# A change to a kernel

A Trainium2 kernel in Tile. Each change is traced through the code before it is run; then its result is given, and at the end why.

## The inputs

From the reference program:

~~~python
D_MODEL = 1024
BATCH = 1
SEQ = 512
DEPTH = 1
N_META = 16
EPS = 1e-6
ATT_HEADS = 8
ATT_HEAD_DIM = 64
ATT_WIDTH = ATT_HEADS * ATT_HEAD_DIM
Q_BLOCK = 128
HGRN_HEADS = 8
HGRN_K = 128
HGRN_V = 128
HGRN_KEY_WIDTH = HGRN_HEADS * HGRN_K
HGRN_WIDTH = HGRN_HEADS * HGRN_V
HGRN_CHUNK = 64
N_GROUPS = 4
EXPERTS_PER_GROUP = 8
N_EXPERTS = N_GROUPS * EXPERTS_PER_GROUP
TOP_K = 2
EXPERT_FF = 512
MOE_BLOCK = 128
IN_SIZES = (ATT_WIDTH, ATT_WIDTH, ATT_WIDTH, ATT_HEADS, HGRN_KEY_WIDTH, HGRN_KEY_WIDTH, HGRN_WIDTH, HGRN_WIDTH, D_MODEL, D_MODEL)
IN_WIDTH = sum(IN_SIZES)
kernel_name = 'hybrid_fox_hgrn2_hier_moe_block'
_drawn_inputs = setup_inputs
def setup_inputs(seed: int = 0) -> dict:
    key = jax.random.key(seed)
    ks = jax.random.split(key, 18)
    n = jax.random.normal
    f32 = jnp.float32
    return {
        'x': n(ks[0], (BATCH, SEQ, D_MODEL), f32),
        'meta_tokens': n(ks[1], (N_META, D_MODEL), f32),
        'norm_mix_w': 1.0 + 0.02 * n(ks[2], (DEPTH, D_MODEL), f32),
        'w_in': n(ks[3], (DEPTH, D_MODEL, IN_WIDTH), f32) * D_MODEL ** -0.5,
        'attn_forget_b': 3.0 + 0.5 * n(ks[4], (DEPTH, ATT_HEADS), f32),
        'hgrn_lb_logits': 0.1 * n(ks[5], (DEPTH + 1, HGRN_KEY_WIDTH), f32),
        'hgrn_norm_w': 1.0 + 0.02 * n(ks[6], (DEPTH, HGRN_V), f32),
        'w_attn_out': n(ks[7], (DEPTH, ATT_WIDTH, D_MODEL), f32) * ATT_WIDTH ** -0.5,
        'w_hgrn_out': n(ks[8], (DEPTH, HGRN_WIDTH, D_MODEL), f32) * HGRN_WIDTH ** -0.5,
        'w_o': n(ks[9], (DEPTH, D_MODEL, D_MODEL), f32) * D_MODEL ** -0.5,
        'norm_ffn_w': 1.0 + 0.02 * n(ks[10], (DEPTH, D_MODEL), f32),
        'w_router_group': n(ks[11], (DEPTH, D_MODEL, N_GROUPS), f32) * D_MODEL ** -0.5,
        'b_router_group': 0.01 * n(ks[12], (DEPTH, N_GROUPS), f32),
        'w_router_expert': n(ks[13], (DEPTH, D_MODEL, N_EXPERTS), f32) * D_MODEL ** -0.5,
        'b_router_expert': 0.01 * n(ks[14], (DEPTH, N_EXPERTS), f32),
        'w_expert_in': n(ks[15], (DEPTH, N_EXPERTS, D_MODEL, 2 * EXPERT_FF), f32) * D_MODEL ** -0.5,
        'w_expert_out': n(ks[16], (DEPTH, N_EXPERTS, EXPERT_FF, D_MODEL), f32) * EXPERT_FF ** -0.5,
        'norm_final_w': 1.0 + 0.02 * n(ks[17], (D_MODEL,), f32),
    }
def setup_inputs(seed=0):
    import zlib
    import numpy as np
    out = dict(_drawn_inputs(seed))
    spreads = {}
    factors = {'norm_mix_w': 2.969,
     'hgrn_norm_w': 16.431,
     'b_router_group': 26.597,
     'b_router_expert': 27.175,
     'norm_final_w': 8.239,
     'norm_ffn_w': 5.762}
    for name, (base, spread) in spreads.items():
        noise = np.random.default_rng([zlib.crc32(name.encode()), seed]).standard_normal(out[name].shape)
        drawn = base * np.exp(spread * noise) if base else spread * noise
        out[name] = jnp.asarray(drawn.astype(out[name].dtype))
    for name, factor in factors.items():
        out[name] = (out[name] * factor).astype(out[name].dtype)
    return out
~~~

## The kernel

This version passes the check below. Parts that the changes do not touch are left out, as marked.

~~~python
from contextlib import ExitStack
import numpy as np
import concourse.bass as bass
import concourse.tile as tile
from concourse import mybir
F32 = mybir.dt.float32
F32R = mybir.dt.float32r
BF16 = mybir.dt.bfloat16
I32 = mybir.dt.int32
U32 = mybir.dt.uint32
AF = mybir.ActivationFunctionType
ALU = mybir.AluOpType
AX = mybir.AxisListType
PSUM = bass.MemoryType.PSUM
M = 16
S = 512
L = M + S
D = 1024
KD = D // 128
NB = S // 128
EPS = 1e-6
NEG = -1.0e30
FAR = float(np.exp(25.0))
SLOT = 4 * L
SLOTS = 13
STREAM = 5
PIECES = 18
NP = 16
RING = 12
AHEAD = 2
class Stage:
    def __init__(self):
        self.side = []
    def add(self, gen):
        self.side.append(gen)
    def step(self, n=1):
        for _ in range(n):
            if not self.side:
                return
            try:
                next(self.side[0])
            except StopIteration:
                self.side.pop(0)
    def drain(self):
        while self.side:
            self.step()
def hybrid_block(tc, I, out, dbg=None):
    nc = tc.nc
    V, A, G, T = nc.vector, nc.scalar, nc.gpsimd, nc.tensor
    ctx = ExitStack()
    with ctx:
        sb = ctx.enter_context(tc.tile_pool(name="sb", bufs=1))
        ps = ctx.enter_context(tc.tile_pool(name="ps", bufs=1, space=PSUM))
        ctx.enter_context(tc.manual_schedule(engines={mybir.EngineType.SP}))
        def st(shape, dt=F32, tag=None, bufs=1, name=None):
            return sb.tile(shape, dt, tag=tag or name, bufs=bufs, name=name or tag)
        def slot(name, n=4, dt=F32, w=None, stream=False):
            t_ = sb.tile([128, SLOT], dt, tag="stream" if stream else "slot", bufs=STREAM if stream else SLOTS, name=name)
            w = w or {4: L, 2: 1024, 1: 2048}[n]
            return t_[:, :n * w].rearrange("p (n w) -> p n w", n=n)
        def piece(name, dt=F32, w=L):
            return sb.tile([128, L], dt, tag="piece", bufs=PIECES, name=name)[:, :w]
        def bank(name, main=False):
            return ps.tile([128, 512], F32, tag="main" if main else "side", bufs=4, name=name)
        ident = st([128, 128], name="ident")
        io = piece("io", F32, 128)
        G.iota(io, pattern=[[1, 128]], base=0, channel_multiplier=-1, allow_small_or_imprecise_dtypes=True)
        V.tensor_scalar(ident, io, 0.0, None, op0=ALU.is_equal)
        identb = st([128, 128], BF16, name="identb")
        V.tensor_copy(identb, ident)
        before = st([128, 128], BF16, name="before")
        V.tensor_scalar(before, io, 0.0, None, op0=ALU.is_gt)
        onesb = st([128, 128], BF16, name="onesb")
        V.memset(onesb, 1.0)
        causal = st([128, 128], BF16, name="causal")
        V.tensor_scalar(causal, io, 0.0, NEG, op0=ALU.is_gt, op1=ALU.mult)
# ... lines 77 to 106 left out
        sel = st([128, 8, 128], BF16, name="sel")
# ... lines 108 to 138 left out
        def rms(src, n, scr):
            ss = st([128, 4], tag="ss", bufs=4, name="ss")
            A.activation(scr[0], src[:, :512], AF.Square, accum_out=ss[:n, 0:1])
            V.scalar_tensor_tensor(scr[1], src[:, 512:], 1.0, src[:, 512:], op0=ALU.mult, op1=ALU.mult,
                                   accum_out=ss[:n, 1:2])
            V.tensor_tensor(ss[:n, 2:3], ss[:n, 0:1], ss[:n, 1:2], op=ALU.add)
            V.tensor_scalar(ss[:n, 2:3], ss[:n, 2:3], 1.0 / D, EPS, op0=ALU.mult, op1=ALU.add)
            G.tensor_tensor(ss[:n, 3:4], ss[:n, 2:3], mhalf[:n, 0:1], op=ALU.pow)
            return ss[:n, 3:4]
        for b in [-1] + list(range(NB)):
            n, src, c0 = (M, xm, 0) if b < 0 else (128, x[b], M + 128 * b)
            y = slot("y", 2)[:, 0]
            r = rms(src, n, [y[:n, :512], y[:n, 512:]])
            V.scalar_tensor_tensor(y[:n], src, r, nmw[:n], op0=ALU.mult, op1=ALU.mult)
            for i in range(2):
                pv = bank("pu").rearrange("p (k t) -> p k t", t=128)
                for k in range(4):
                    T.transpose(pv[:, k, :n], y[:n, 512 * i + 128 * k:512 * i + 128 * k + 128], ident[:n, :n])
                a, b_ = uh[i][:, :, c0:c0 + n], ul[i][:, :, c0:c0 + n]
                A.activation(a, pv[:, :, :n], AF.Copy)
                V.tensor_tensor(b_, pv[:, :, :n], a.bitcast(F32), op=ALU.subtract)
        stage = Stage()
        state = {"n": 0}
        loads, tiles, made = [], [], {}
        def want(src, cols, parts):
            for o in parts:
                tiles.append((len(loads), o, min(parts[1] if len(parts) > 1 else cols, cols - o)))
            loads.append((src, cols))
        want(I["w_fa"], 1024, [0])
# ... lines 168 to 184 left out
        def fetch(i):
            if i < len(loads) and ("l", i) not in made:
                w = slot("w", 1, stream=True)[:, 0]
                nc.sync.dma_start(w[:, :loads[i][1]], loads[i][0])
                made["l", i] = w
        def cut(i):
            if i >= len(tiles) or ("s", i) in made:
                return
            li, o, c = tiles[i]
            fetch(li)
            w = made["l", li][:, o:o + c]
            ws = slot("ws", 2, F32R, stream=True)
            wh, wl = ws[:, 0, :c], ws[:, 1, :c]
            A.activation(wh, w, AF.Copy)
            V.tensor_tensor(wl, w, wh.bitcast(F32), op=ALU.subtract)
            made["s", i] = wh.rearrange("p (k c) -> p k c", c=128), wl.rearrange("p (k c) -> p k c", c=128)
        def weights():
            i = state["n"]
            state["n"] += 1
            fetch(tiles[i][0])
            cut(i)
            if i + 1 < len(tiles):
                for j in range(AHEAD + 1):
                    fetch(tiles[i + 1][0] + j)
                cut(i + 1)
            return made.pop(("s", i))
        def mm3(p, wh, wl, mh, ml, nk):
            for k in range(nk):
                for j, (a, m) in enumerate(((wh, mh), (wh, ml), (wl, mh))):
                    for i, pp in enumerate(p):
                        T.matmul(pp, a[:, k], m(k, i), start=(k == 0 and j == 0), stop=(k == nk - 1 and j == 2))
                stage.step()
        def proj(full):
            wh, wl = weights()
            if full:
                p = [bank("pj", True), bank("pk", True)]
                mm3([a[:, 0:264] for a in p], wh, wl, lambda k, i: uh[k // 4][:, k % 4, 264 * i:264 * i + 264],
                    lambda k, i: ul[k // 4][:, k % 4, 264 * i:264 * i + 264], KD)
                return [a[:, 0:264] for a in p]
            p = bank("pj", True)
            mm3([p], wh, wl, lambda k, i: uh[k // 4][:, k % 4, M:], lambda k, i: ul[k // 4][:, k % 4, M:], KD)
            return p
        def logistic(dst, src, floor=False):
            o = 0
            for p in src:
                A.activation(dst[:, o:o + p.shape[-1]], p, AF.Exp, scale=-1.0)
                o += p.shape[-1]
            if floor:
                V.tensor_scalar(dst, dst, FAR, None, op0=ALU.min)
            A.activation(dst, dst, AF.Ln, bias=1.0)
            A.activation(dst, dst, AF.Exp, scale=-1.0)
        def both(f, dst, src):
            for i in range(2):
                f(dst[:, 264 * i:264 * i + 264], src[i])
        pf = proj(True)
        fz = slot("fz")
        z, az, cf, t2 = (fz[:96, j] for j in range(4))
        both(lambda o, i_: V.tensor_scalar(o, i_[:96], fcol[:96], None, op0=ALU.add), z, pf)
        V.scalar_tensor_tensor(az, z, -1.0, z, op0=ALU.mult, op1=ALU.min)
        A.activation(az, az, AF.Exp)
        A.activation(az, az, AF.Ln, bias=1.0)
        V.scalar_tensor_tensor(z, z, 0.0, az, op0=ALU.min, op1=ALU.subtract)
        V.tensor_tensor_scan(cf, zero1[:96].to_broadcast([96, L]), z, 0.0, op0=ALU.add, op1=ALU.add)
        cb = st([128, L], BF16, name="cb")
        V.memset(cb, 0.0)
        V.tensor_copy(cb[0:96], cf)
        V.tensor_tensor(t2, cf, cb[0:96], op=ALU.subtract)
        V.tensor_copy(cb[32:64], t2[32:64])
        V.tensor_copy(cb[64:96], t2[64:96])
        V.tensor_tensor(t2[64:96], t2[64:96], cb[64:96], op=ALU.subtract)
        V.tensor_copy(cb[64:96], t2[64:96])
        if dbg:
            nc.sync.dma_start(dbg["c"], cf[0:8])
        lb = st([128, 4, 8], name="lb")
        V.tensor_tensor(lb[:, 2], lbl[:, 0], lbl[:, 1], op=ALU.max)
        for r in range(2):
            V.tensor_tensor(lb[:, r], lbl[:, r], lb[:, 2], op=ALU.subtract)
            A.activation(lb[:, r], lb[:, r], AF.Exp)
        V.tensor_tensor(lb[:, 2], lb[:, 0], lb[:, 1], op=ALU.add)
        V.reciprocal(lb[:, 3], lb[:, 2])
        V.tensor_tensor(lb[:, 0], lb[:, 0], lb[:, 3], op=ALU.mult)
        V.tensor_scalar(lb[:, 1], lb[:, 0], -1.0, 1.0, op0=ALU.mult, op1=ALU.add)
        ohT_h = [slot(f"ohh{i}", 4, F32R, S) for i in range(2)]
        ohT_l = [slot(f"ohl{i}", 4, F32R, S) for i in range(2)]
        sT = [st([128, NB, 128], tag="sT", bufs=2, name=f"sT{i}") for i in range(2)]
        sD = [st([128, NB, 32], tag="sD", bufs=2, name=f"sD{i}") for i in range(2)]
        for i in range(2):
            V.memset(sT[i], 0.0)
            V.memset(sD[i], 0.0)
        LEV = (64, 32, 16, 8, 4)
        def hgrn(h, f, b, q, v, g, kd, qe):
            br = b[:, M:]
            def by(ap, w):
                return ap.rearrange("p (c t) -> p c t", t=w)
            ea, eb = slot("ea", 4, F32, S), slot("eb", 4, F32, S)
            fs = slot("fs", 4, F32, S)
            lev = [ea[:, 0], ea[:, 1], ea[:, 2], ea[:, 3], fs[:, 0]]
            qdg, kdg = eb[:, 0], eb[:, 2]
            vt, ss = (by(fs[:, j], 128) for j in (2, 3))
            pv = bank("pv")
            for c in range(NB):
                T.transpose(pv[:, 128 * c:128 * c + 128], v[:, M + 128 * c:M + 128 * c + 128], ident)
            A.activation(vt.rearrange("p c t -> p (c t)"), pv, AF.Copy)
            V.tensor_tensor(by(eb[:, 1], 128), by(br, 128)[:, :, 127:128].to_broadcast([128, 4, 128]), by(br, 128),
                            op=ALU.subtract)
            A.activation(eb[:, 1], eb[:, 1], AF.Exp)
            em = st([128, M], tag="em", bufs=2, name="em")
            A.activation(em, b[:, 0:M], AF.Exp, scale=-1.0, bias=b[:, M - 1:M])
            yield
            def levels(js):
                for j in js:
                    w = LEV[j]
                    n = S // (2 * w)
                    e, bb = by(lev[j], 2 * w), by(br, 2 * w)
                    an = bb[:, :, w - 1:w].to_broadcast([128, n, w])
                    V.tensor_tensor(e[:, :, :w], an, bb[:, :, :w], op=ALU.subtract)
                    V.tensor_tensor(e[:, :, w:], bb[:, :, w:], an, op=ALU.subtract)
            kr = f[:, M:]
            levels((0,))
            V.tensor_tensor(kd[:, M:], kr, eb[:, 1], op=ALU.mult)
            V.tensor_tensor(kd[:, 0:M], f[:, 0:M], em, op=ALU.mult)
            yield
            levels((1,))
            A.activation(ea[:, 0:2], ea[:, 0:2], AF.Exp)
            yield
            pk = bank("pk")
            for c in range(NB - 1):
                T.transpose(pk[:, 128 * c:128 * c + 128], kd[:, M + 128 * c:M + 128 * c + 128], ident)
            kt = st([128, NB - 1, 128], tag="kt", bufs=1, name="kt")
            V.tensor_copy(kt.rearrange("p c t -> p (c t)"), pk[:, :384])
            yield
            pm = bank("pm")
            T.transpose(pm[:M, 0:128], v[:, 0:M], ident)
            T.transpose(pm[:M, 128:256], kd[:, 0:M], ident)
            mt = st([M, 256], tag="mt", bufs=1, name="mt")
            V.tensor_copy(mt, pm[:M, :256])
            A.activation(eb[:, 3], br, AF.Exp)
            yield
            levels((2, 3))
            A.activation(ea[:, 2:4], ea[:, 2:4], AF.Exp)
            yield
            pi = bank("pi")
            T.matmul(pi[:, 0:128], mt[:, 128:256], mt[:, 0:128], start=True, stop=True)
            for c in range(NB - 1):
                T.matmul(pi[:, 128 * c + 128:128 * c + 256], kt[:, c], vt[:, c], start=True, stop=True)
            A.activation(ss[:, 0], pi[:, 0:128], AF.Copy)
            yield
            levels((4,))
            V.tensor_tensor(by(eb[:, 0], 4), by(br, 4), by(br, 4)[:, :, 1:2].to_broadcast([128, 128, 4]), op=ALU.subtract)
            A.activation(fs[:, 0], fs[:, 0], AF.Exp)
            A.activation(eb[:, 2], eb[:, 0], AF.Exp, scale=-1.0)
            A.activation(eb[:, 0], eb[:, 0], AF.Exp)
            yield
            for c in range(NB - 1):
                V.scalar_tensor_tensor(ss[:, c + 1], ss[:, c], eb[:, 3, 128 * c + 127:128 * c + 128],
                                       pi[:, 128 * c + 128:128 * c + 256], op0=ALU.mult, op1=ALU.add)
            yield
            yield
            for j, w in enumerate(LEV):
                e = by(lev[j], 2 * w)
                V.tensor_tensor(e[:, :, :w], e[:, :, :w], by(kr, 2 * w)[:, :, :w], op=ALU.mult)
                V.tensor_tensor(e[:, :, w:], e[:, :, w:], by(q, 2 * w)[:, :, w:], op=ALU.mult)
                yield
            V.tensor_tensor(kdg, kr, eb[:, 2], op=ALU.mult)
            V.tensor_tensor(qdg, q, eb[:, 0], op=ALU.mult)
            yield
            V.tensor_tensor(qe, q, eb[:, 3], op=ALU.mult)
            yield
            yield
            pc, pd = bank("pc"), bank("pd")
            p4, d4 = by(pc, 128), by(pd, 128)
            l64, l32, l16, l8, l4 = lev
            for c in range(NB):
                o = 128 * c
                T.matmul(p4[0:64, c, 64:128], l64[:, o:o + 64], l64[:, o + 64:o + 128], start=True, stop=True)
                for j in range(2):
                    r = slice(64 * j, 64 * j + 32)
                    T.matmul(p4[r, c, 64 * j + 32:64 * j + 64], l32[:, o + 64 * j:o + 64 * j + 32],
                             l32[:, o + 64 * j + 32:o + 64 * j + 64], start=True, stop=True)
                for j in range(4):
                    r, o = slice(32 * j, 32 * j + 32), 128 * c + 32 * j
                    T.matmul(d4[r, c, 0:32], kdg[:, o:o + 32], qdg[:, o:o + 32], start=True, stop=True)
                    for z_, (l, w) in enumerate(((l4, 4), (l8, 8), (l16, 16))):
                        T.matmul(d4[r, c, 32 + 16 * z_:48 + 16 * z_], l[:, o:o + 32],
                                 by(l[:, o:o + 32], 2 * w)[:, :, w:], start=True, stop=True)
                yield
            sc, sd = sT[h % 2], sD[h % 2]
            V.copy_predicated(sd, m4c, d4[:, :, 0:32])
            for z_, w in enumerate((4, 8, 16)):
                V.copy_predicated(sd.rearrange("p c (a t) -> p c a t", t=2 * w)[:, :, :, w:],
                                  mx_[w].rearrange("p c (a t) -> p c a t", t=w),
                                  d4[:, :, 32 + 16 * z_:48 + 16 * z_].rearrange("p c (a t) -> p c a t", t=w))
            A.activation(sc[0:64, :, 64:128], p4[0:64, :, 64:128], AF.Copy)
            A.activation(sc[0:32, :, 32:64], p4[0:32, :, 32:64], AF.Copy)
            A.activation(sc[64:96, :, 96:128], p4[64:96, :, 96:128], AF.Copy)
            for j in range(4):
                r = slice(32 * j, 32 * j + 32)
                if j % 2:
                    A.activation(sc[r, :, r], sd[r], AF.Copy)
                else:
                    V.tensor_copy(sc[r, :, r], sd[r])
            for _ in range(4):
                yield
            po = bank("po")
            for c in range(NB):
                T.matmul(po[:, 128 * c:128 * c + 128], sc[:, c], vt[:, c], start=True, stop=False)
                T.matmul(po[:, 128 * c:128 * c + 128], qe[:, 128 * c:128 * c + 128], ss[:, c], start=False, stop=True)
            sq, on = eb[:, 1], eb[:, 2]
            A.activation(sq, po, AF.Square)
            rs = st([128, 3, 4], tag="rs", bufs=2, name="rs")
            V.tensor_reduce(rs[:, 0], sq.rearrange("p (c t) -> p c t", t=128), axis=AX.X, op=ALU.add)
            V.tensor_scalar(rs[:, 1], rs[:, 0], 1.0 / 128, EPS, op0=ALU.mult, op1=ALU.add)
            G.tensor_tensor(rs[:, 2], rs[:, 1], mhalf[:, 0:4], op=ALU.pow)
            V.tensor_tensor(on.rearrange("p (c t) -> p c t", t=128), po.rearrange("p (c t) -> p c t", t=128),
                            rs[:, 2, :, None].to_broadcast([128, 4, 128]), op=ALU.mult)
            for _ in range(4):
                yield
            oo = eb[:, 0]
            pt = bank("pt")
            for c in range(NB):
                T.transpose(pt[:, 128 * c:128 * c + 128], on[:, 128 * c:128 * c + 128], ident)
            V.scalar_tensor_tensor(oo, pt, hnw, g, op0=ALU.mult, op1=ALU.mult)
            A.activation(ohT_h[h // 4][:, h % 4], oo, AF.Copy)
            V.tensor_tensor(ohT_l[h // 4][:, h % 4], oo, ohT_h[h // 4][:, h % 4].bitcast(F32), op=ALU.subtract)
            yield
        for h in range(8):
            pf = proj(True)
            f, v, b, lf, kd = (piece(n_) for n_ in ("f", "v", "b", "lf", "kd"))
            q, g, qe = (piece(n_, F32, S) for n_ in ("q", "g", "qe"))
            logistic(f, pf, True)
            pi = proj(True)
            both(lambda o, i_: A.activation(o, i_, AF.Copy), v, pi)
            V.tensor_scalar(f, f, lb[:, 1, h:h + 1], lb[:, 0, h:h + 1], op0=ALU.mult, op1=ALU.add)
            A.activation(lf, f, AF.Ln)
            V.tensor_tensor_scan(b, reset, lf, 0.0, op0=ALU.mult, op1=ALU.add)
            V.tensor_scalar(f, f, -1.0, 1.0, op0=ALU.mult, op1=ALU.add)
            pq = proj(False)
            A.activation(q, pq, AF.Copy, scale=128 ** -0.5)
            pg = proj(False)
            logistic(g, [pg])
            stage.add(hgrn(h, f, b, q, v, g, kd, qe))
        mix = [slot(f"mix{i}", 4, F32, S) for i in range(2)]
        for d in range(KD):
            pg = proj(False)
            logistic(mix[d // 4][:, d % 4], [pg])
        stage.drain()
        if dbg:
            for i in range(2):
                nc.sync.dma_start(dbg["ohn"][i], ohT_h[i].bitcast(F32))
        for d in range(KD):
            wh, wl = weights()
            p = bank("py", True)
            mm3([p], wh, wl, lambda k, i: ohT_h[k // 4][:, k % 4], lambda k, i: ohT_l[k // 4][:, k % 4], KD)
            V.tensor_tensor(mix[d // 4][:, d % 4], p, mix[d // 4][:, d % 4], op=ALU.mult)
        oaT_h, oaT_l = slot("oah", 4, F32R, S), slot("oal", 4, F32R, S)
        def attend(pr, q, k, v, on):
            pv = bank("pv")
            for c in range(NB):
                T.transpose(pv[:, 128 * c:128 * c + 128], v[:, M + 128 * c:M + 128 * c + 128], ident)
            pa = slot("pa")
            vt = pa[:, 2, :S].rearrange("p (c t) -> p c t", t=128)
            on = on.rearrange("p (c t) -> p c t", t=128)
            A.activation(vt.rearrange("p c t -> p (c t)"), pv, AF.Copy)
            pm = bank("pm")
            T.transpose(pm[:M, 0:128], v[:, 0:M], ident)
            vm = st([M, 128], tag="mt", bufs=1, name="vm")
            V.tensor_copy(vm, pm[:M, :128])
            rs = st([128, 8], tag="rsa", bufs=2, name="rsa")
            yield
            for hh in range(2):
                hd = slice(64 * hh, 64 * hh + 64)
                pt_ = slot("pts", 16, F32, 128)
                pts, pmt = pt_[:, :10], pt_[:M, 12:16]
                tr = iter(())
                for i in range(NB):
                    P = M + 128 * i
                    qt = q[hd, 128 * i:128 * i + 128]
                    j = 4 * hh + i
                    pe = pa[:, j % 2]
                    parts = [(bank("s"), 0, P + 128)] if i < 3 else [(bank("s"), 0, P), (bank("s2"), P, 128)]
                    for (sp, k0, n) in parts:
                        T.matmul(sp[:, :n], qt, k[hd, k0:k0 + n], start=True, stop=False)
                        T.matmul(sp[:, :n], sel[:, 2 * pr + hh], cb[:, k0:k0 + n], start=False, stop=(k0 + n <= P))
                        if k0 + n > P:
                            T.matmul(sp[:, n - 128:n], identb, causal, start=False, stop=True)
                    yield
                    mx = st([128, 4], tag="mx", bufs=4, name="mx")
                    for jj, (sp, k0, n) in enumerate(parts):
                        V.tensor_reduce(mx[:, jj:jj + 1], sp[:, :n], axis=AX.X, op=ALU.max, negate=True)
                    if i == 3:
                        V.tensor_tensor(mx[:, 0:1], mx[:, 0:1], mx[:, 1:2], op=ALU.min)
                    for jj, (sp, k0, n) in enumerate(parts):
                        A.activation(pe[:, k0:k0 + n], sp[:, :n], AF.Exp, bias=mx[:, 0:1],
                                     accum_out=rs[:, j:j + 1] if jj == 0 else mx[:, 2:3])
                    if i == 3:
                        V.tensor_tensor(rs[:, j:j + 1], rs[:, j:j + 1], mx[:, 2:3], op=ALU.add)
                    yield
                    yield from tr
                    def turned(i, pe):
                        pt = bank("ptr")
                        for c in range(i + 1):
                            T.transpose(pt[:, 128 * c:128 * c + 128], pe[:, M + 128 * c:M + 128 * c + 128], ident)
                        o = i * (i + 1) // 2
                        V.tensor_copy(pts[:, o:o + i + 1].rearrange("p c t -> p (c t)"), pt[:, :128 * (i + 1)])
                        yield
                        pt2 = bank("ptm")
                        T.transpose(pt2[:M, :128], pe[:, 0:M], ident)
                        V.tensor_copy(pmt[:, i], pt2[:M, :128])
                        yield
                    tr = turned(i, pe)
                yield from tr
                po = bank("poa")
                for i in range(NB):
                    o = i * (i + 1) // 2
                    T.matmul(po[:, 64 * i:64 * i + 64], pmt[:, i], vm[:, hd], start=True, stop=False)
                    for c in range(i + 1):
                        T.matmul(po[:, 64 * i:64 * i + 64], pts[:, o + c], vt[:, c, hd], start=False, stop=(c == i))
                V.reciprocal(rs[:, 4 * hh:4 * hh + 4], rs[:, 4 * hh:4 * hh + 4])
                V.tensor_tensor(on[:, :, hd], po[:, :256].rearrange("p (c t) -> p c t", t=64),
                                rs[:, 4 * hh:4 * hh + 4, None].to_broadcast([128, 4, 64]), op=ALU.mult)
                yield
            pt = bank("pt")
            for c in range(NB):
                T.transpose(pt[:, 128 * c:128 * c + 128], on[:, c], ident)
            A.activation(oaT_h[:, pr], pt, AF.Copy)
            V.tensor_tensor(oaT_l[:, pr], pt, oaT_h[:, pr].bitcast(F32), op=ALU.subtract)
            yield
        for pr in range(4):
            pk = proj(True)
            k_, v_, q_, on_ = piece("k"), piece("v"), piece("q", F32, S), piece("on", F32, S)
            both(lambda o, i_: A.activation(o, i_, AF.Copy), k_, pk)
            pq = proj(False)
            A.activation(q_, pq, AF.Copy, scale=0.125)
            pv_ = proj(True)
            both(lambda o, i_: A.activation(o, i_, AF.Copy), v_, pv_)
            stage.add(attend(pr, q_, k_, v_, on_))
        ga = [piece(f"ga{d}", F32, S) for d in range(KD)]
        for d in range(KD):
            pg = proj(False)
            logistic(ga[d], [pg])
        stage.drain()
        if dbg:
            nc.sync.dma_start(dbg["oa"], oaT_h.bitcast(F32))
        mhl = [slot(f"mhl{b}", 2, F32R) for b in range(NB)]
        mixh, mixl = ([m[:, j].rearrange("p (d t) -> p d t", d=KD) for m in mhl] for j in range(2))
        for d in range(KD):
            wh, wl = weights()
            p = bank("py", True)
            mm3([p], wh, wl, lambda k, i: oaT_h[:, k], lambda k, i: oaT_l[:, k], 4)
            g, t = ga[d], mix[d // 4][:, d % 4]
            V.tensor_tensor(g, p, g, op=ALU.mult)
            V.tensor_tensor(t, t, g, op=ALU.add)
            for b in range(NB):
                tt = t[:, 128 * b:128 * b + 128]
                A.activation(mixh[b][:, d], tt, AF.Copy)
                V.tensor_tensor(mixl[b][:, d], tt, mixh[b][:, d].bitcast(F32), op=ALU.subtract)
        if dbg:
            for b in range(NB):
                nc.sync.dma_start(dbg["mixed"][b], mixh[b].bitcast(F32))
        nffn = [piece(f"nffn{n}", F32, S) for n in range(2)]
        for n in range(2):
            nc.sync.dma_start(nffn[n], I["norm_ffn"][:, 512 * n:512 * n + 512].to_broadcast([128, 512]))
        wr = st([128, KD, 36], name="wrt")
        nc.sync.dma_start(wr, I["w_rt"])
        br = st([128, 36], name="brt")
        nc.sync.dma_start(br, I["b_rt"].to_broadcast([128, 36]))
        iota32 = st([128, 32], name="iota32")
        G.iota(iota32, pattern=[[1, 32]], base=0, channel_multiplier=0, allow_small_or_imprecise_dtypes=True)
# ... lines 553 to 560 left out
        def route(tb):
            vhl = slot("vhl", 2, F32R)
            vh.append(vhl[:, 0])
            vl.append(vhl[:, 1])
            vi = [piece(f"vi{n}", F32, S) for n in range(2)]
            vT = [piece(f"vT{n}", F32, S).rearrange("p (k t) -> p k t", t=128) for n in range(2)]
            r = rms(x[tb], 128, vi)
            for n in range(2):
                c = slice(512 * n, 512 * n + 512)
                V.scalar_tensor_tensor(vi[n], x[tb][:, c], r, nffn[n], op0=ALU.mult, op1=ALU.mult)
                A.activation(vh[tb][:, c], vi[n], AF.Copy)
                pv = bank("pvt").rearrange("p (k t) -> p k t", t=128)
                for k in range(4):
                    T.transpose(pv[:, k], vi[n][:, 128 * k:128 * k + 128], ident)
                A.activation(vT[n], pv, AF.Copy)
            for n in range(2):
                c = slice(512 * n, 512 * n + 512)
                V.tensor_tensor(vl[tb][:, c], vi[n], vh[tb][:, c].bitcast(F32), op=ALU.subtract)
            pl = bank("plg")
            for k in range(KD):
                T.matmul(pl[:, :36], vT[k // 4][:, k % 4], wr[:, k], start=(k == 0), stop=(k == KD - 1))
            lg = st([128, 40], tag="lg", bufs=2, name="lg")
            V.memset(lg[:, 4:8], NEG)
            V.tensor_tensor(lg[:, 0:4], pl[:, 0:4], br[:, 0:4], op=ALU.add)
            V.tensor_tensor(lg[:, 8:40], pl[:, 4:36], br[:, 4:36], op=ALU.add)
            m = st([128, 64], tag="rt", bufs=2, name="rt")
            mi = st([128, 16], U32, tag="rti", bufs=2, name="rti")
            V.max(m[:, 0:8], lg[:, 0:8])
            V.max_index(mi[:, 0:8], m[:, 0:8], lg[:, 0:8])
            V.tensor_scalar(m[:, 8:9], m[:, 0:1], -1.0, None, op0=ALU.mult)
            A.activation(m[:, 9:13], lg[:, 0:4], AF.Exp, bias=m[:, 8:9], accum_out=m[:, 13:14])
            V.reciprocal(m[:, 14:15], m[:, 13:14])
            V.tensor_copy(m[:, 15:16], mi[:, 0:1])
            V.tensor_scalar(m[:, 16:20], iota32[:, 0:4], m[:, 15:16], NEG, op0=ALU.not_equal, op1=ALU.mult)
            em = st([128, 32], tag="emr", bufs=2, name="emr")
            V.tensor_tensor(em.rearrange("p (g e) -> p g e", g=4), lg[:, 8:40].rearrange("p (g e) -> p g e", g=4),
                            m[:, 16:20, None].to_broadcast([128, 4, 8]), op=ALU.add)
            V.max(m[:, 24:32], em)
            V.max_index(mi[:, 8:16], m[:, 24:32], em)
            V.tensor_tensor(m[:, 32:33], m[:, 25:26], m[:, 24:25], op=ALU.subtract)
            A.activation(m[:, 33:34], m[:, 32:33], AF.Exp)
            V.tensor_scalar(m[:, 34:35], m[:, 33:34], 1.0, None, op0=ALU.add)
            V.reciprocal(m[:, 35:36], m[:, 34:35])
            V.tensor_tensor(m[:, 36:37], m[:, 35:36], m[:, 14:15], op=ALU.mult)
            V.tensor_tensor(m[:, 37:38], m[:, 36:37], m[:, 33:34], op=ALU.mult)
            V.tensor_copy(m[:, 38:40], mi[:, 8:10])
            o1 = st([128, 4, 32], tag="o1", bufs=2, name="o1")
            for j in range(2):
                V.tensor_scalar(o1[:, j], iota32, m[:, 38 + j:39 + j], None, op0=ALU.is_equal)
            V.tensor_tensor(o1[:, 2], o1[:, 0], o1[:, 1], op=ALU.add)
            V.tensor_copy(ob[:, tb], o1[:, 2])
            V.tensor_scalar(o1[:, 1], o1[:, 1], m[:, 37:38], None, op0=ALU.mult)
            V.scalar_tensor_tensor(o1[:, 3], o1[:, 0], m[:, 36:37], o1[:, 1], op0=ALU.mult, op1=ALU.add)
            V.tensor_tensor(gate[:, tb], o1[:, 3, 0:16], o1[:, 3, 16:32], op=ALU.add)
            pr = bank("prk")
            for j in range(tb):
                T.matmul(pr[:, :32], onesb, ob[:, j], start=(j == 0), stop=False)
            T.matmul(pr[:, :32], before, ob[:, tb], start=(tb == 0), stop=True)
            V.scalar_tensor_tensor(rm[:, tb], pr[:, :32], 1.0, o1[:, 2], op0=ALU.add, op1=ALU.mult)
        def count():
            pc = bank("pcn")
            for j in range(NB):
                T.matmul(pc[:, :32], onesb, ob[:, j], start=(j == 0), stop=(j == NB - 1))
            V.tensor_scalar(extra[:, 0], pc[:, :32], 64.0, None, op0=ALU.is_gt)
            for j in range(1, NB):
                V.scalar_tensor_tensor(extra[:, 0], pc[:, :32], 64.0 + 128 * j, extra[:, 0], op0=ALU.is_gt, op1=ALU.add)
            V.tensor_reduce(extra[:, 1, 0:1], extra[:, 0], axis=AX.X, op=ALU.add)
            V.tensor_copy(extrai[:, 0:32], extra[:, 0])
            V.tensor_copy(extrai[:, 32:33], extra[:, 1, 0:1])
        chunks = {}
        def ahead(i):
            if i < 12 * NP and i not in chunks:
                w = slot("ch", 1, stream=i % RING >= RING - STREAM)[:, 0]
                nc.sync.dma_start(w, I["w_e"][i])
                chunks[i] = w
        def chunk(i):
            ahead(i)
            for j in range(i + 1, i + RING):
                ahead(j)
            return chunks.pop(i)
        for n in range(2):
            def part(p, tb, k, ab):
                cc = slice(512 * (k % 2), 512 * (k % 2) + 512)
                a, b_ = (z_.rearrange("p k c -> p (k c)")[:, cc] for z_ in ab)
                mh, ml = mixh[tb][:, k], mixl[tb][:, k]
                T.matmul(p, mh, a, start=(k == 0), stop=False)
                T.matmul(p, ml, a, start=False, stop=False)
                T.matmul(p, mh, b_, start=False, stop=(k == KD - 1))
            def add(p, tb):
                c = slice(512 * n, 512 * n + 512)
                V.tensor_tensor(x[tb][:, c], p, x[tb][:, c], op=ALU.add)
            if n == 0:
# ... lines 653 to 658 left out
                for tb in range(NB):
                    add(pp[tb], tb)
            else:
                ws = [weights() for _ in range(4)]
                for i in range(RING):
                    ahead(i)
                for tb in range(NB):
# ... lines 666 to 669 left out
                    route(tb)
        stage.drain()
        count()
        if dbg:
            for tb in range(NB):
                nc.sync.dma_start(dbg["h1"][128 * tb:128 * tb + 128], x[tb])
        J = {}
        def places(p):
            P_ = piece("P", F32R, S).rearrange("p (b t) -> p b t", b=NB)
            V.tensor_tensor(P_.rearrange("p b (e s) -> p b e s", e=2), iota1[:, None, None, :].to_broadcast([128, NB, 2, 64]),
                            rm.rearrange("p b (e j) -> p b e j", e=2)[:, :, :, p:p + 1].to_broadcast([128, NB, 2, 64]),
                            op=ALU.is_equal)
            J[p] = P_
        def gather(p):
            P_ = J[p]
            pg = [bank("pg") for _ in range(2)]
            xg = [piece(f"xg{n}", F32, S) for n in range(2)]
            for n in range(2):
                for tb in range(NB):
                    for j, vv in enumerate((vh, vl)):
                        T.matmul(pg[n], P_[:, tb], vv[tb][:, 512 * n:512 * n + 512],
                                 start=(tb == 0 and j == 0), stop=(tb == NB - 1 and j == 1))
                A.activation(xg[n], pg[n], AF.Copy)
            J[p] = [P_, xg]
        def turn(p):
# ... lines 695 to 704 left out
            PT = piece("PT", F32R, S)
# ... lines 706 to 744 left out
        def scatter(p):
            PT, yh, yl = J.pop(p)
            for tb in range(NB):
                for n in range(2):
                    po = bank("pout")
                    T.matmul(po, PT[:, tb], yh[n], start=True, stop=False)
                    T.matmul(po, PT[:, tb], yl[n], start=False, stop=True)
                    c = slice(512 * n, 512 * n + 512)
                    V.scalar_tensor_tensor(x[tb][:, c], po, gate[:, tb, p:p + 1], x[tb][:, c], op0=ALU.mult, op1=ALU.add)
                    yield
                if p == NP - 1:
                    finish(tb)
# ... lines 757 to 759 left out
        def finish(tb):
            o = [piece(f"o{n}", F32, S) for n in range(2)]
            r = rms(x[tb], 128, o)
            for n in range(2):
                c = slice(512 * n, 512 * n + 512)
                V.scalar_tensor_tensor(o[n], x[tb][:, c], r, nfin[n], op0=ALU.mult, op1=ALU.mult)
                nc.sync.dma_start(out[128 * tb:128 * tb + 128, c], o[n])
# ... lines 767 to 778 left out
        for _ in fill:
            pass
        with tc.If(nc.values_load(extrai[0:1, 32:33], min_val=0, max_val=16) > 0):
# ... lines 782 to 785 left out
            for half in range(2):
                with tc.For_i(0, 16) as p:
# ... lines 788 to 791 left out
                    with tc.For_i(0, nb):
                        P_ = piece("Px", F32R, S).rearrange("p (b t) -> p b t", b=NB)
# ... lines 794 to 796 left out
                        PT = piece("PTx", F32R, S).rearrange("p (b t) -> p b t", b=NB)
# ... lines 798 to 852 left out
    def tiles(m):
        k, c = m.shape
        return m.reshape(k // 128, 128, c // 128, 128).transpose(2, 1, 0, 3).reshape(c // 128, 128, k)
# ... lines 856 to 867 left out
    def pairs(m, n=2):
        t = tiles(m)
        return t.reshape(8 // n, n, 128, -1).transpose(0, 2, 1, 3).reshape(8 // n, 128, -1)
# ... lines 871 to 881 left out
def kernel(**inputs):
    import concourse.bacc as bacc
    from concourse.bass_utils import run_bass_kernel_spmd
    nc = bacc.Bacc("TRN2", target_bir_lowering=False, num_devices=1)
    arrays = lay_out({k: np.asarray(v) for k, v in inputs.items()})
    ins = {k: nc.dram_tensor(k, a.shape, mybir.dt.from_np(a.dtype), kind="ExternalInput").ap() for k, a in arrays.items()}
    out = nc.dram_tensor("out", (1, S, D), F32, kind="ExternalOutput").ap()
    with tile.TileContext(nc) as tc:
        hybrid_block(tc, ins, out.rearrange("b s d -> (b s) d"))
    r = run_bass_kernel_spmd(nc, [arrays], core_ids=[0])
    return r.results[0]["out"]
~~~

## The check

Each version is built for the chip and then run in the instruction-level simulator with its race detector on. The run must end, and the outputs must be finite and agree with the reference within bounds. A version can fail by a data race, a semaphore race, a deadlock, NaN or inf, wrong values, a read of memory that it has not written, or a refusal by the build. The simulator fills memory that was never written with NaN and refuses most reads of bytes that still belong to an earlier tile. Tile gives a tile its slot at its first write; tiles of one tag take their slots in the order in which the code first writes them, while other ready work may be reordered; a deadlock over slots is found when the kernel is built.

## Change 1, to the kernel above

~~~diff
--- before.py
+++ after.py
@@ -300,9 +300,10 @@
                     V.tensor_tensor(e[:, :, :w], an, bb[:, :, :w], op=ALU.subtract)
                     V.tensor_tensor(e[:, :, w:], bb[:, :, w:], an, op=ALU.subtract)
             kr = f[:, M:]
-            levels((0,))
             V.tensor_tensor(kd[:, M:], kr, eb[:, 1], op=ALU.mult)
             V.tensor_tensor(kd[:, 0:M], f[:, 0:M], em, op=ALU.mult)
+            yield
+            levels((0,))
             yield
             levels((1,))
             A.activation(ea[:, 0:2], ea[:, 0:2], AF.Exp)
@@ -344,7 +345,8 @@
                 e = by(lev[j], 2 * w)
                 V.tensor_tensor(e[:, :, :w], e[:, :, :w], by(kr, 2 * w)[:, :, :w], op=ALU.mult)
                 V.tensor_tensor(e[:, :, w:], e[:, :, w:], by(q, 2 * w)[:, :, w:], op=ALU.mult)
-                yield
+                if j % 2:
+                    yield
             V.tensor_tensor(kdg, kr, eb[:, 2], op=ALU.mult)
             V.tensor_tensor(qdg, q, eb[:, 0], op=ALU.mult)
             yield
@@ -397,7 +399,7 @@
             G.tensor_tensor(rs[:, 2], rs[:, 1], mhalf[:, 0:4], op=ALU.pow)
             V.tensor_tensor(on.rearrange("p (c t) -> p c t", t=128), po.rearrange("p (c t) -> p c t", t=128),
                             rs[:, 2, :, None].to_broadcast([128, 4, 128]), op=ALU.mult)
-            for _ in range(4):
+            for _ in range(6):
                 yield
             oo = eb[:, 0]
             pt = bank("pt")
@@ -437,87 +439,95 @@
             mm3([p], wh, wl, lambda k, i: ohT_h[k // 4][:, k % 4], lambda k, i: ohT_l[k // 4][:, k % 4], KD)
             V.tensor_tensor(mix[d // 4][:, d % 4], p, mix[d // 4][:, d % 4], op=ALU.mult)
         oaT_h, oaT_l = slot("oah", 4, F32R, S), slot("oal", 4, F32R, S)
-        def attend(pr, q, k, v, on):
+        def attend(pr, q, k, v):
+            pa = slot("pa")
+            pe, vt = pa[:, 0:3], pa[:, 3, :S].rearrange("p (c t) -> p c t", t=128)
             pv = bank("pv")
             for c in range(NB):
                 T.transpose(pv[:, 128 * c:128 * c + 128], v[:, M + 128 * c:M + 128 * c + 128], ident)
-            pa = slot("pa")
-            vt = pa[:, 2, :S].rearrange("p (c t) -> p c t", t=128)
-            on = on.rearrange("p (c t) -> p c t", t=128)
             A.activation(vt.rearrange("p c t -> p (c t)"), pv, AF.Copy)
+            yield
             pm = bank("pm")
             T.transpose(pm[:M, 0:128], v[:, 0:M], ident)
             vm = st([M, 128], tag="mt", bufs=1, name="vm")
             V.tensor_copy(vm, pm[:M, :128])
-            rs = st([128, 8], tag="rsa", bufs=2, name="rsa")
-            yield
-            for hh in range(2):
-                hd = slice(64 * hh, 64 * hh + 64)
-                pt_ = slot("pts", 16, F32, 128)
-                pts, pmt = pt_[:, :10], pt_[:M, 12:16]
-                tr = iter(())
-                for i in range(NB):
-                    P = M + 128 * i
-                    qt = q[hd, 128 * i:128 * i + 128]
-                    j = 4 * hh + i
-                    pe = pa[:, j % 2]
-                    parts = [(bank("s"), 0, P + 128)] if i < 3 else [(bank("s"), 0, P), (bank("s2"), P, 128)]
-                    for (sp, k0, n) in parts:
-                        T.matmul(sp[:, :n], qt, k[hd, k0:k0 + n], start=True, stop=False)
-                        T.matmul(sp[:, :n], sel[:, 2 * pr + hh], cb[:, k0:k0 + n], start=False, stop=(k0 + n <= P))
+            yield
+            hd = [slice(64 * h, 64 * h + 64) for h in range(2)]
+            pt_ = [slot("pt", 1)[:, 0] for _ in range(2)]
+            pts = [p[:, 0:1664] for p in pt_]
+            META = (1664, 1792, 1920, 896)
+            def turned(i, ps_):
+                pm = bank("ptm")
+                for h in range(2):
+                    pt = bank("ptr")
+                    for c in range(i + 1):
+                        T.transpose(pt[:, 128 * c:128 * c + 128], ps_[h][:, M + 128 * c:M + 128 * c + 128], ident)
+                    T.transpose(pm[:M, 128 * h:128 * h + 128], ps_[h][:, 0:M], ident)
+                    dst = bass.AP(pts[h].tensor, pts[h].offset + 128 * i, [list(pts[h].ap[0]), [384, i + 1], [1, 128]])
+                    V.tensor_copy(dst, pt[:, :128 * (i + 1)].rearrange("p (c t) -> p c t", t=128))
+                    V.tensor_copy(pt_[h][:M, META[i]:META[i] + 128], pm[:M, 128 * h:128 * h + 128])
+                    yield
+            tr = iter(())
+            for i in range(NB):
+                P = M + 128 * i
+                qt = [q[hd[h], 128 * i:128 * i + 128] for h in range(2)]
+                sp = [bank("s") for _ in range(2)]
+                if i < 3:
+                    parts = [[(sp[h], 0, P + 128)] for h in range(2)]
+                else:
+                    parts = [[(sp[h], 0, P), (bank("s2"), P, 128)] for h in range(2)]
+                for j in range(len(parts[0])):
+                    for h in range(2):
+                        p_, k0, n = parts[h][j]
+                        T.matmul(p_[:, :n], qt[h], k[hd[h], k0:k0 + n], start=True, stop=False)
+                    for h in range(2):
+                        p_, k0, n = parts[h][j]
+                        T.matmul(p_[:, :n], sel[:, 2 * pr + h], cb[:, k0:k0 + n], start=False, stop=(k0 + n <= P))
                         if k0 + n > P:
-                            T.matmul(sp[:, n - 128:n], identb, causal, start=False, stop=True)
-                    yield
-                    mx = st([128, 4], tag="mx", bufs=4, name="mx")
-                    for jj, (sp, k0, n) in enumerate(parts):
-                        V.tensor_reduce(mx[:, jj:jj + 1], sp[:, :n], axis=AX.X, op=ALU.max, negate=True)
+                            T.matmul(p_[:, n - 128:n], identb, causal, start=False, stop=True)
+                yield
+                ps_ = [pe[:, (2 * i + h) % 3] for h in range(2)]
+                for h in range(2):
+                    mx = st([128, 8], tag="mx", bufs=4, name="mx")
+                    for jj, (p_, k0, n) in enumerate(parts[h]):
+                        V.tensor_reduce(mx[:, jj:jj + 1], p_[:, :n], axis=AX.X, op=ALU.max, negate=True)
                     if i == 3:
                         V.tensor_tensor(mx[:, 0:1], mx[:, 0:1], mx[:, 1:2], op=ALU.min)
-                    for jj, (sp, k0, n) in enumerate(parts):
-                        A.activation(pe[:, k0:k0 + n], sp[:, :n], AF.Exp, bias=mx[:, 0:1],
-                                     accum_out=rs[:, j:j + 1] if jj == 0 else mx[:, 2:3])
+                    for jj, (p_, k0, n) in enumerate(parts[h]):
+                        A.activation(ps_[h][:, k0:k0 + n], p_[:, :n], AF.Exp, bias=mx[:, 0:1],
+                                     accum_out=mx[:, 2 + jj:3 + jj])
                     if i == 3:
-                        V.tensor_tensor(rs[:, j:j + 1], rs[:, j:j + 1], mx[:, 2:3], op=ALU.add)
+                        V.tensor_tensor(mx[:, 2:3], mx[:, 2:3], mx[:, 3:4], op=ALU.add)
+                    V.reciprocal(mx[:, 4:5], mx[:, 2:3])
+                    V.tensor_scalar(ps_[h][:, :P + 128], ps_[h][:, :P + 128], mx[:, 4:5], None, op0=ALU.mult)
                     yield
-                    yield from tr
-                    def turned(i, pe):
-                        pt = bank("ptr")
-                        for c in range(i + 1):
-                            T.transpose(pt[:, 128 * c:128 * c + 128], pe[:, M + 128 * c:M + 128 * c + 128], ident)
-                        o = i * (i + 1) // 2
-                        V.tensor_copy(pts[:, o:o + i + 1].rearrange("p c t -> p (c t)"), pt[:, :128 * (i + 1)])
-                        yield
-                        pt2 = bank("ptm")
-                        T.transpose(pt2[:M, :128], pe[:, 0:M], ident)
-                        V.tensor_copy(pmt[:, i], pt2[:M, :128])
-                        yield
-                    tr = turned(i, pe)
-                yield from tr
-                po = bank("poa")
-                for i in range(NB):
-                    o = i * (i + 1) // 2
-                    T.matmul(po[:, 64 * i:64 * i + 64], pmt[:, i], vm[:, hd], start=True, stop=False)
-                    for c in range(i + 1):
-                        T.matmul(po[:, 64 * i:64 * i + 64], pts[:, o + c], vt[:, c, hd], start=False, stop=(c == i))
-                V.reciprocal(rs[:, 4 * hh:4 * hh + 4], rs[:, 4 * hh:4 * hh + 4])
-                V.tensor_tensor(on[:, :, hd], po[:, :256].rearrange("p (c t) -> p c t", t=64),
-                                rs[:, 4 * hh:4 * hh + 4, None].to_broadcast([128, 4, 64]), op=ALU.mult)
+                    next(tr, None)
+                    yield
+                tr = turned(i, ps_)
                 yield
-            pt = bank("pt")
+            yield from tr
+            po = bank("poa")
             for c in range(NB):
-                T.transpose(pt[:, 128 * c:128 * c + 128], on[:, c], ident)
-            A.activation(oaT_h[:, pr], pt, AF.Copy)
-            V.tensor_tensor(oaT_l[:, pr], pt, oaT_h[:, pr].bitcast(F32), op=ALU.subtract)
+                for h in range(2):
+                    T.matmul(po[hd[h], 128 * c:], vt[:, c, hd[h]], pt_[h][:, 512 * c:384 * c + 512],
+                             start=(c == 0), stop=(c == NB - 1))
+                if c == 0:
+                    for (o, c0, n) in ((META[0], 0, 384), (META[3], 384, 128)):
+                        for h in range(2):
+                            T.matmul(po[hd[h], c0:c0 + n], vm[:, hd[h]], pt_[h][:M, o:o + n], start=False, stop=False)
+                yield
+            A.activation(oaT_h[:, pr], po, AF.Copy)
+            V.tensor_tensor(oaT_l[:, pr], po, oaT_h[:, pr].bitcast(F32), op=ALU.subtract)
             yield
         for pr in range(4):
             pk = proj(True)
-            k_, v_, q_, on_ = piece("k"), piece("v"), piece("q", F32, S), piece("on", F32, S)
+            k_, v_, q_ = piece("k"), piece("v"), piece("q", F32, S)
             both(lambda o, i_: A.activation(o, i_, AF.Copy), k_, pk)
             pq = proj(False)
             A.activation(q_, pq, AF.Copy, scale=0.125)
             pv_ = proj(True)
             both(lambda o, i_: A.activation(o, i_, AF.Copy), v_, pv_)
-            stage.add(attend(pr, q_, k_, v_, on_))
+            stage.add(attend(pr, q_, k_, v_))
         ga = [piece(f"ga{d}", F32, S) for d in range(KD)]
         for d in range(KD):
             pg = proj(False)
~~~

### Trace

1. Hunks in order.
- hgrn: `levels((0,))` moves below the two `kd` writes, with a yield between. Touches `ea[:, 0]`, `kd`.
- hgrn: the LEV loop yields only for odd `j`.
- hgrn: the wait before `oo` grows from 4 to 6 yields.
- attend: `on` and `rsa` go; `pa` holds three score rows plus `vt`; two `pt` slots replace the per-head `pts`; both heads run in one loop; probabilities are normalised before transposing; `po` accumulates directly in transposed form into `oaT_h/l`; `mx` widens to 8.
- caller: the piece `on` goes.

2. First hunk: does anything read `ea[:, 0]` before its write? The first reader is `A.activation(ea[:, 0:2], ea[:, 0:2], AF.Exp)`, still after both `levels((0,))` and `levels((1,))`. `kd` reads `eb[:, 1]` and `em`, both written before the first yield. First writes in tag "slot" stay in the order fs, eb, ea. Closed.

3. The yields decide how many heads hold pieces at once. Old hgrn count: 8 through `levels((4,))`, 2, 5, 1, 2, 4, 4, 4, 1 = 31. New: +1, −3, +2 = 31. With the StopIteration step that is 32, and one head's four `proj` calls give 4 × 8 = 32 steps. Backlog is unchanged. After `j == 4` the kdg work follows without a yield, which only lengthens one step.

4. attend's yields: 2, then per `i` one after the scores, two for each head, one at the end: 6 × 4 = 24; then 2 from the last `turned`, 4 from `po`, 1 final: 33, 34 steps with the stop. Old: 1 + 2 × 17 + 1 = 36, 37 steps. The generator is shorter, and each holds three pieces where it held four. When pr = 3 writes its pieces, after about 56 steps, attends 1, 2 and 3 hold 9 pieces. With 8 `ga` the total never exceeds 17 of 18.

5. Do two `pt` slots plus `pa` overfill the 13 slots of tag "slot"? Live in attention, taking `uh`/`ul` as four (their allocation is left out): 4, `mix` 2, `oah`/`oal` 2, `pa` 1, `pt` 2 = 11. The four `oh` tiles have their last readers in the `py` loop before attend. The next attend's tiles wait only on readers earlier in code. `mhl` follows the drain. No slot cycle appears.

6. Side PSUM, four buffers. For i < 3: `sp` takes two banks. Then head 0 consumes `sp[0]`, and `turned(i-1)` first writes `ptr` and `ptm`, giving `sp[1]`, `ptr`, `ptm` = 3. For i = 3: s0, s1, s2_0, s2_1 = 4. Is any `ptm` still live then? `turned(1)` made its second copy at i = 2, h = 1, so no. Head 0 then reads s0 and s2_0 before `next(tr, None)` takes two banks: s1, s2_1, ptr, ptm = 4. Head 1 frees two before the second `ptr`. `po` is alone in its phase; projections use "main". It fits exactly.

7. Three score rows for two heads: `(2 * i + h) % 3` gives (0,1), (2,0), (1,2), (0,1). At i = 1, head 0 writes row 2, `turned(0)` reads row 0, head 1 writes row 0, `turned(0)` reads row 1. At i = 2, row 1 is written, row 2 read, row 2 written, row 0 read. At i = 3, row 0 is written, row 1 read, row 1 written, row 2 read. Every overwrite follows its reader in the code, and Tile orders write after read. `turned` takes `i` and `ps_` as arguments, so the late generator does not see the new ones.

8. The packed layout: `dst` starts at 128·i, step 384, count i + 1; block (c, i) sits at 384c + 128i. Row c covers i = c..3, hence 512c up to 384c + 512: [0,512), [512,896), [1024,1280), [1536,1664). META takes 1664, 1792, 1920 and the hole 896..1024. No overlap; the end is 2048, the width of `slot("pt", 1)`. The furthest `dst` element at i = 3 is 384 + 1152 + 128 = 1664. The Trainium skill's SBUF page warns about hand-built patterns whose later dims step whole rows; here the step 384 stays inside the 2112-element row and dim 0 keeps the original partition pair, so the warning does not apply. Source and destination are both [128, i+1, 128].

9. Are any bytes read unwritten? `po` begins after `yield from tr` has finished `turned(3)`; all ten blocks and four META blocks per head are written by then. Transposes read up to M + 128(i+1) = P + 128, all covered by Exp and the scale. META reads use only partitions 0..15, the ones copied. `mx[:, 3:4]` is read only for i = 3, where jj = 1 wrote it; `mx[:, 4:5]` comes from the reciprocal just before.

10. Accumulation in `po`. c = 0: head 0 starts over partitions 0..63 and 512 columns, head 1 over 64..127. Does head 1's start clear head 0's bits? The Trainium skill's PSUM page gives the zero region as the bank times the quadrants written; quadrants 2–3 are not 0–1. META matmuls (columns 0..383 and 384..511) and c = 1..3 (columns 128c..511, widths 384, 256, 128) then add. `stop` covers only the last 128 columns, which that page says changes nothing on the chip.

11. Do different row tiles meet in one bank? Head 0 and head 1 score matmuls use rows 0..63 and 64..127, but write separate `sp` tiles; two live tiles never share a bank. In `po` the operands start at partition 0 for K = 128 and K = 16 alike; only column positions 0 and 64 differ, matching output partitions. Two heads' transposes into one `ptm` bank use different columns, and head 0's part is copied out before head 1's write.

12. Values: `mx[:, 0:1]` holds the negated maximum; at i = 3 the min of negatives is taken and the two sums added. Dividing before the value product equals the old division afterwards. Output [head dim, query] at column 128c + 128(i − c) = 128i matches the old transposed `on`. Operands are F32 as before. `vm` is [16,128], written before use, in tag "mt".

13. Space: `mx` adds four 16-byte increments, `rsa` loses two of 32 bytes; no growth beyond tile padding. No GpSimd or DMA access to PSUM is added.

14. No fault is established. The riskiest new access is the hand-built `dst` in the shared `pt` row, closed by the spans of step 8 and by `po` reading only `pt_[h][:, 512 * c:384 * c + 512]` and the META blocks; next is the exact fit of four side banks, closed by the read of s0 and s2_0 before `next(tr, None)`. The remaining doubt is how the builder takes the hand-built pattern and the K = 16 matmul at column 64. A pass is expected.

Verdict before the run: it passes the check (chance of passing: 84 in 100).

### Result

The version passed the check.

## Why change 1 passed

A near version deadlocked:

~~~text
DeadlockException: Deadlock detected!
Tile lg_6037 (needed by I-6038, InstMemset from kernel.py::584) is waiting for a slot of tag 'lg' (without tag= or offset=, a tile's tag is its name) of pool 'sb' (bufs=2); all of that tag's slots are held by lg_5838, lg_5937.
Tile ea_3209 (needed by I-3230, InstTensorTensor from kernel.py::300) is waiting for a slot of tag 'slot' of pool 'sb' (bufs=13); all of that tag's slots are held by eb_3210, fs_3211, mix0_3002, ohh0_358, ohh1_359, ohl0_360, ohl1_361, uh0_154, uh1_155, ul0_156, ul1_157, x0_138, x1_139.
[cut]
~~~

From that version to this one (the hunks that bear on the fault; 2 others are left out):

~~~diff
--- before.py
+++ after.py
@@ -346,5 +346,6 @@
                 V.tensor_tensor(e[:, :, :w], e[:, :, :w], by(kr, 2 * w)[:, :, :w], op=ALU.mult)
                 V.tensor_tensor(e[:, :, w:], e[:, :, w:], by(q, 2 * w)[:, :, w:], op=ALU.mult)
-                yield
+                if j % 2:
+                    yield
             V.tensor_tensor(kdg, kr, eb[:, 2], op=ALU.mult)
             V.tensor_tensor(qdg, q, eb[:, 0], op=ALU.mult)
~~~

The easiest break is in tag "slot", 13 slots, as the `mix` loop begins. The near message shows ten already held: four `oh` tiles, four `uh`/`ul`, `x0`, `x1`. Three remain for the last head's `fs`, `eb`, `ea`.

Tiles of a tag take slots in code order of first write (the rule given with the check). `mix0` is not freed until the mixing after the `py` loop, which needs every head's `ohT`. So head 7 must write `ea` before `mix0` is first written.

Here each `hgrn` takes 31 yields plus the stop: 32 steps, equal to four `proj` calls of 8. Head 7 starts on the first step of gate `d = 0` and writes `ea` on the third; `logistic(mix[0]...)` follows the eighth.

The near version lacks `if j % 2:`, so it takes 34 yields, 35 steps. Over seven heads 21 steps pile up. `mix0` is first written after eight, while head 7 would write `ea` on step 24. The message names that state: `ea_3209` waits while `eb_3210`, `fs_3211` and `mix0_3002` hold the last three slots. The `lg_6037` wait is likely downstream. The attend rewrite is not what the message points to. Found at build, so no program reaches a chip.

The trace in hindsight. Step 3 decided it, with 31 yields and the StopIteration step balanced as 32 steps against 32, but it tied the count to pieces and never to the first write of `mix0` ahead of `ea`.

Step 5 is false: "Live in attention ... = 11". The message shows `x0` and `x1` also in tag "slot", so 13 are live, exactly full. It still fits, because `oah`/`oal` take the last two and the next `pa` waits on readers earlier in code. Its "taking `uh`/`ul` as four" was a guess on left-out lines; the message confirms it.

The other recounted numbers hold. The pass settles the doubts over the hand-built `dst` and the K = 16 matmul for the builder and simulator only; on a chip, not run.

To carry over. When a change adds or removes yields in interleaved work, recount steps per generator against steps supplied, then check which tile of a full tag is first written earlier, the last generator's scratch or the next phase's long-lived tile.
